# A change to a kernel

A Trainium2 kernel in Tile. Each change is traced through the code before it is run; then its result is given, and at the end why.

## The inputs

From the reference program:

~~~python
D_MODEL = 1024
BATCH = 1
SEQ = 128
DEPTH = 2
DEC_BATCH = 1
DEC_SEQ = 512
PAST_LEN = 128
GRID_W = 64
POOL_WIDTH = 256
POOL_GROUPS = 4
POOL_WINDOWS = (2, 4, 8, 16)
POOL_GROUP_DIM = POOL_WIDTH // POOL_GROUPS
CONV_WIDTH = 256
CONV_TAPS = 31
N_HEADS = 8
N_KV_HEADS = 2
HEAD_DIM = 64
Q_GROUP = N_HEADS // N_KV_HEADS
ATTN_WIDTH = N_HEADS * HEAD_DIM
KV_WIDTH = N_KV_HEADS * HEAD_DIM
MIX_WIDTH = POOL_WIDTH + CONV_WIDTH + ATTN_WIDTH
ATTN_OFFSET = POOL_WIDTH + 2 * CONV_WIDTH
IN_WIDTH = ATTN_OFFSET + ATTN_WIDTH + 2 * KV_WIDTH
WINDOW = 128
BLOCK = 128
D_FF = 2816
N_MOD = 9
ROPE_THETA = 10000.0
EPS = 1e-6
NEG_INF = -1e30
kernel_name = 'hymba_pool_conv_swa_macaron_dit_step'
_drawn_inputs = setup_inputs
def setup_inputs(seed: int = 0) -> dict:
    key = jax.random.key(seed)
    ks = jax.random.split(key, 26)
    D = D_MODEL
    def nrm(k, shape, s):
        return jax.random.normal(k, shape, jnp.float32) * s
    cache_shape = (DEC_BATCH, DEPTH, PAST_LEN, N_KV_HEADS, HEAD_DIM)
    return {
        'x_prompt': nrm(ks[0], (BATCH, SEQ, D), 1.0),
        'x_sample': nrm(ks[1], (DEC_BATCH, DEC_SEQ, D), 1.0),
        'cache_k': nrm(ks[2], cache_shape, 1.0),
        'cache_v': nrm(ks[3], cache_shape, 1.0),
        'c': nrm(ks[4], (DEC_BATCH, D), 1.0),
        'c_ctx': nrm(ks[5], (D,), 1.0),
        'mod_w': nrm(ks[6], (DEPTH, D, N_MOD * D), 0.5 * D ** -0.5),
        'mod_b': nrm(ks[7], (DEPTH, N_MOD * D), 0.02),
        'norm_g': 1.0 + nrm(ks[8], (DEPTH, 3, D), 0.02),
        'ffn1_wi': nrm(ks[9], (DEPTH, D, 2 * D_FF), D ** -0.5),
        'ffn1_wo': nrm(ks[10], (DEPTH, D_FF, D), D_FF ** -0.5),
        'ffn2_wi': nrm(ks[11], (DEPTH, D, 2 * D_FF), D ** -0.5),
        'ffn2_wo': nrm(ks[12], (DEPTH, D_FF, D), D_FF ** -0.5),
        'w_in': nrm(ks[13], (DEPTH, D, IN_WIDTH), D ** -0.5),
        'w_out': nrm(ks[14], (DEPTH, MIX_WIDTH, D), MIX_WIDTH ** -0.5),
        'pool_w': nrm(ks[15], (DEPTH, POOL_GROUPS, POOL_GROUP_DIM, POOL_GROUP_DIM), POOL_GROUP_DIM ** -0.5),
        'pool_scale': 1.0 + nrm(ks[16], (DEPTH, POOL_WIDTH), 0.1),
        'conv_dw': nrm(ks[17], (DEPTH, CONV_TAPS, CONV_WIDTH), CONV_TAPS ** -0.5),
        'conv_b': nrm(ks[18], (DEPTH, CONV_WIDTH), 0.02),
        'conv_norm_g': 1.0 + nrm(ks[19], (DEPTH, CONV_WIDTH), 0.02),
        'conv_pw': nrm(ks[20], (DEPTH, CONV_WIDTH, CONV_WIDTH), CONV_WIDTH ** -0.5),
        'q_norm_g': 1.0 + nrm(ks[21], (DEPTH, HEAD_DIM), 0.02),
        'k_norm_g': 1.0 + nrm(ks[22], (DEPTH, HEAD_DIM), 0.02),
        'sink': nrm(ks[23], (DEPTH, N_HEADS), 0.5),
    }
def setup_inputs(seed=0):
    import zlib
    import numpy as np
    out = dict(_drawn_inputs(seed))
    spreads = {}
    factors = {'cache_k': 4.528,
     'cache_v': 3.638,
     'norm_g': 2.832,
     'pool_scale': 2.871,
     'conv_b': 8.0,
     'conv_norm_g': 8.0,
     'q_norm_g': 8.0,
     'k_norm_g': 3.324,
     'sink': 8.0}
    for name, (base, spread) in spreads.items():
        noise = np.random.default_rng([zlib.crc32(name.encode()), seed]).standard_normal(out[name].shape)
        drawn = base * np.exp(spread * noise) if base else spread * noise
        out[name] = __import__('jax').numpy.asarray(drawn.astype(out[name].dtype))
    for name, factor in factors.items():
        out[name] = (out[name] * factor).astype(out[name].dtype)
    return out
~~~

## The kernel

This version passes the check below. Parts that the changes do not touch are left out, as marked.

~~~python
from contextlib import ExitStack
import numpy as np
import concourse.bass as bass
import concourse.tile as tile
from concourse import mybir
from concourse._compat import with_exitstack
F32 = mybir.dt.float32
F32R = mybir.dt.float32r
I32 = mybir.dt.int32
AF = mybir.ActivationFunctionType
ALU = mybir.AluOpType
PSUM = bass.MemoryType.PSUM
P = 128
D = 1024
KD = D // P
NLAT = 512
NCTX = 128
T = NLAT + NCTX
HALF = T // 2
DEPTH = 2
DFF = 2816
NH = DFF // P
EPS = 1e-6
TAPS = 31
GRID_W = 64
SEG = ((0, NLAT, 0), (NLAT, T, 1))
GROUPS = ((0, 6), (6, 12), (12, 18), (18, 22))
CPAD = TAPS // 2
CLEN = CPAD + NLAT + CPAD + NCTX + CPAD
COUT = NLAT + CPAD + NCTX
PPAD = 8
PLEN = PPAD + NLAT + PPAD + NCTX + PPAD
TMP = 688
FILL = (1,) * 20
FILL_MODS = ((5, 7, 6, 8), (1,), (5, 7, 6, 8))
BANKS = {"a": 3, "s": 2, "t": 1, "o": 1, "x": 1}
POOL_TAPS = 30
CONV_AT = 19
TAP_PLAN = ((1,) * 10 + (2,) * 10, (3,) * 10 + (0,) * 10)
EARLY = (2, 4)
PLAN = (0, 1, 0, 1, 0, 1, 0, 1, 0, 1, 0, 1, 0, 1, 0, 1, 0, 1, 0, 1)
WINDOWS = ((0, 3, 3), (0, 4, 1), (1, 4, 1), (2, 3, 0))
LTILE = (0, 1, 3, 4)
C_COS, C_SIN, C_MASK, C_EDGE, C_ID, C_SEL, C_W = 0, 512, 1024, 1792, 1872, 2000, 2002
C_N = 2004
def shape_constants():
    c = np.zeros((P, C_N), np.float32)
    t = np.arange(NLAT)
    inv = (10000.0 ** (-np.arange(0, 32, 2, dtype=np.float32) / np.float32(32))).astype(np.float32)
    for p in range(P):
        d = p % 64
        pos = (t // GRID_W if d < 32 else t % GRID_W).astype(np.float32)
        ang = pos * inv[d % 16]
        c[p, C_COS:C_COS + NLAT] = np.cos(ang)
        c[p, C_SIN:C_SIN + NLAT] = np.sin(ang) * (-1.0 if d % 32 < 16 else 1.0)
    q = np.arange(P)[:, None]
    k = np.arange(P)[None, :]
    c[:, C_MASK + 128:C_MASK + 256] = np.where(k >= q, 0.0, -1e30)
    c[:, C_MASK + 512:C_MASK + 640] = np.where(k <= q, 0.0, -1e30)
# ... lines 60 to 76 left out
def backbone(ctx: ExitStack, tc: tile.TileContext, ins, consts, y_prompt, y_sample, out_k, out_v):
    nc = tc.nc
    V, A, G, PE = nc.vector, nc.scalar, nc.gpsimd, nc.tensor
    one = ctx.enter_context(tc.tile_pool(name="one", bufs=1))
    wpool = ctx.enter_context(tc.tile_pool(name="w", bufs=2))
    work = ctx.enter_context(tc.tile_pool(name="work", bufs=2))
    psum = ctx.enter_context(tc.tile_pool(name="psum", bufs=2, space=PSUM))
    pair_no = [0]
    recent = {}
    use = {"pairs": ("aa", "ss", "at")}
    def bank(name, tag="o"):
        return psum.tile([P, 512], F32, tag=tag, name=name, bufs=BANKS[tag])
    def bank_pair(name):
        tags = use["pairs"][pair_no[0] % len(use["pairs"])]
        pair_no[0] += 1
        return bank(name + "_a", tags[0]), bank(name + "_b", tags[1])
    def tmp(name, n=T, dt=F32):
        return work.tile([P, n], dt, tag="tmp", name=name, padded_shape=[P, TMP], bufs=7)
    def half(name, n=512):
        return work.tile([P, n], F32, tag="S", name=name, padded_shape=[P, 512], bufs=7)
    def act(shape, dt, name):
        return work.tile(shape, dt, tag="act", name=name, bufs=9)
    def small(name, n):
        return work.tile([P, n], F32, tag="small", name=name, padded_shape=[P, 16], bufs=24)
    X = one.tile([P, KD, T], F32, name="X")
    con = one.tile([P, C_N], F32, name="con")
    nc.scalar.dma_start(out=con[:, C_ID:C_N], in_=consts[:, C_ID:C_N])
    ident = con[:, C_ID:C_ID + P]
    sel = con[:, C_SEL:C_SEL + 2]
    ones = one.tile([P, P], F32, name="ones")
    V.memset(ones, 1.0)
    def transposed(rows, name, srcs, queue):
        t = tmp(name + "_r", P)
        for r0, src in srcs:
            n = src.shape[0]
            queue.dma_start(out=t[r0:r0 + n, 0:src.shape[1]], in_=src)
        ps = bank(name + "_ps")
        PE.transpose(ps[:, :rows], t[:rows, :], ident[:rows, :rows])
        o = one.tile([P, rows], F32, name=name)
        V.tensor_copy(o, ps[:, :rows])
        return o
    cT = transposed(16, "cT", [
        (0, ins["c"].rearrange("b (k p) -> (b k) p", p=P)),
        (8, ins["c_ctx"].rearrange("(k p) -> k p", p=P)),
    ], nc.sync)
    C = one.tile([P, KD, 32], F32, name="C")
    V.memset(C, 0.0)
    for i in range(2):
        A.activation(out=C[:, :, i], in_=cT[:, 8 * i:8 * i + 8], func=AF.Silu)
    def bias_of(l, queue):
        return transposed(72, f"mod_b{l}", [(0, ins["mod_b"][l].rearrange("(r p) -> r p", p=P))], queue)
    mod_b = [bias_of(0, nc.scalar)]
    vec = transposed(60, "vec", [
        (0, ins["norm_g"].rearrange("l j (k p) -> (l j k) p", p=P)),
        (48, ins["pool_scale"].rearrange("l (k p) -> (l k) p", p=P)),
        (52, ins["conv_b"].rearrange("l (k p) -> (l k) p", p=P)),
        (56, ins["conv_norm_g"].rearrange("l (k p) -> (l k) p", p=P)),
    ], nc.scalar)
    par = {}
    def late_parameters():
        nc.gpsimd.dma_start(out=con[:, 0:C_ID], in_=consts[:, 0:C_ID])
        mod_b.append(bias_of(1, nc.gpsimd))
        par["taps"] = transposed(DEPTH * TAPS * 2, "taps", [(0, ins["conv_dw"].rearrange("l t (k p) -> (l t k) p", p=P))], nc.gpsimd)
        qkg = one.tile([P, 4], F32, name="qkg")
        for i, nm in enumerate(("q_norm_g", "k_norm_g")):
            for h in range(2):
                nc.gpsimd.dma_start(out=qkg[64 * h:64 * h + 64, 2 * i:2 * i + 2], in_=ins[nm].rearrange("l d -> d l"))
        sink = one.tile([P, 16], F32, name="sink")
        nc.gpsimd.dma_start(out=sink, in_=ins["sink"].rearrange("l h -> (l h)").partition_broadcast(P))
        nsink = one.tile([P, 16], F32, name="nsink")
        V.tensor_scalar(out=nsink, in0=sink, scalar1=-1.0, scalar2=None, op0=ALU.mult)
        par.update(qkg=qkg, sink=sink, nsink=nsink)
    for i in range(5):
        xt = act([P, D], F32, f"xt{i}")
        src = ins["x_sample"][0, i * P:(i + 1) * P, :] if i < 4 else ins["x_prompt"][0]
        nc.sync.dma_start(out=xt, in_=src)
        for q in range(2):
            ps = bank(f"xT{i}{q}", "ast"[(2 * i + q) % 3])
            for kk in range(4):
                k = 4 * q + kk
                PE.transpose(ps[:, kk * P:(kk + 1) * P], xt[:, k * P:(k + 1) * P], ident)
            V.tensor_copy(out=X[:, 4 * q:4 * q + 4, i * P:(i + 1) * P], in_=ps.rearrange("p (k t) -> p k t", k=4))
    modv = [one.tile([P, 9, KD, 2], F32, name=f"modv{l}") for l in range(DEPTH)]
    def modulation(l, v):
        st = {}
        def step(t):
            if t == 0:
                st["ps"] = bank(f"mod_{l}_{v}", "x")
            ps = st["ps"]
            raw = wpool.tile([P, 2, D], F32, tag="raw", name=f"mw_{l}_{v}_{t}", bufs=3)
            nc.sync.dma_start(
                out=raw,
                in_=ins["mod_w"][l, 2 * t * P:(2 * t + 2) * P, v * D:(v + 1) * D].rearrange("(k p) f -> p k f", p=P),
            )
            for kk in range(2):
                k = 2 * t + kk
                w = raw[:, kk, :].rearrange("p (j g c) -> p j g c", g=4, c=32)
                for g in range(4):
                    PE.matmul(ps[32 * g:32 * g + 32, 0:256], C[:, k, :], w[:, :, g, :], start=(k == 0), stop=(k == KD - 1))
            if t < 3:
                return
            mt = half(f"modT_{l}_{v}", 256)
            V.transpose(out=mt, in_=ps[:, 0:256])
            b = mod_b[l][:, v * KD:(v + 1) * KD].unsqueeze(2).to_broadcast([P, KD, 2])
            V.tensor_tensor(out=modv[l][:, v], in0=mt.rearrange("p (j c) -> p j c", c=32)[:, :, 0:2], in1=b, op=ALU.add)
        return [lambda t=t: step(t) for t in range(4)]
    def mod_steps(l, vs):
        return [f for v in vs for f in modulation(l, v)]
    def asmall(name):
        return work.tile([P, 2], F32, tag="asmall", name=name, bufs=16)
    def scale_of(l, j):
        a = small(f"a_{l}_{j}", 16)
        o = (l * 3 + j) * KD
        g = vec[:, o:o + KD].unsqueeze(2).to_broadcast([P, KD, 2])
        av = a.rearrange("p (k c) -> p k c", c=2)
        V.scalar_tensor_tensor(out=av, in0=modv[l][:, 3 * j + 1], scalar=1.0, in1=g, op0=ALU.add, op1=ALU.mult)
        return av
    def rsqrt(v, n, name):
        y = small(name + "_y", n)
        V.tensor_scalar(out=y.bitcast(I32), in0=v.bitcast(I32), scalar1=-0.5, scalar2=1597463007.0, op0=ALU.mult, op1=ALU.add)
        for i in range(3):
            w = small(f"{name}_w{i}", n)
            V.tensor_tensor(out=w, in0=y, in1=y, op=ALU.mult)
            V.scalar_tensor_tensor(out=w, in0=w, scalar=-0.5, in1=v, op0=ALU.mult, op1=ALU.mult)
            y2 = small(f"{name}_y{i}", n)
            V.scalar_tensor_tensor(out=y2, in0=w, scalar=1.5, in1=y, op0=ALU.add, op1=ALU.mult)
            y = y2
        return y
    def rstd_diag(acc, n, name):
        ps = bank(name + "_ss")
        for i in range(5):
            PE.matmul(ps[:, i:i + 1], acc[:, i * P:(i + 1) * P], ones[:, 0:1], start=True, stop=True)
        v = small(name + "_v", 5)
        V.tensor_scalar(out=v, in0=ps[:, 0:5], scalar1=1.0 / n, scalar2=EPS, op0=ALU.mult, op1=ALU.add)
        y = rsqrt(v, 5, name)
        dg = tmp(name + "_dg")
        dv = dg.rearrange("p (i c) -> p i c", c=P)
        V.tensor_tensor(out=dv, in0=ident.unsqueeze(1).to_broadcast([P, 5, P]), in1=y.unsqueeze(2).to_broadcast([P, 5, P]), op=ALU.mult)
        return dg
    def rstd_spread(dg, name, R):
        if R is None:
            R = work.tile([P, T], F32, tag="R", name=name, bufs=1)
        pbs = bank_pair(name)
        for s in range(2):
            pb = pbs[s]
            PE.matmul(pb[:, :HALF], ones, dg[:, s * HALF:(s + 1) * HALF], start=True, stop=True)
            A.activation(out=R[:, s * HALF:(s + 1) * HALF], in_=pb[:, :HALF], func=AF.Copy)
        return R
    def rstd_later(acc, n, name):
        R = []
        def get():
            if not R:
                R.append(rstd_spread(rstd_diag(acc, n, name), name, None))
            return R[0]
        return get
    def raw_tile(src, nk, name):
        raw = wpool.tile([P, nk, 256], F32, tag="raw", name=name, padded_shape=[P, KD, 256], bufs=3)
        nc.sync.dma_start(out=raw, in_=src.rearrange("(k p) f -> p k f", p=P))
        return raw
    def split_w(raw, nk, c, name):
        wh = wpool.tile([P, nk, P], F32R, tag="wh", name=name + "_h", padded_shape=[P, KD, P])
        wl = wpool.tile([P, nk, P], F32R, tag="wl", name=name + "_l", padded_shape=[P, KD, P])
        src = raw[:, :, c * P:(c + 1) * P]
        recent["act"] = A.activation(out=wh, in_=src, func=AF.Copy)
        V.tensor_tensor(out=wl, in0=src, in1=wh.bitcast(F32), op=ALU.subtract)
        return wh, wl
    def half_product(w, moving, nk, ps, lo, n):
        wh, wl = w
        for k in range(nk):
            h, l = moving(k)
            for i, (ww, xx) in enumerate(((wh, h), (wh, l), (wl, h))):
                PE.matmul(ps[:, :n], ww[:, k, :], xx[:, lo:lo + n], start=(k == 0 and i == 0), stop=(k == nk - 1 and i == 2))
    def product(w, moving, nk, extra, name, order=None):
        wh, wl = w
        pa, pb = bank_pair(name)
        nb = HALF + extra
        order = order or range(nk)
        for k in order:
            h, l = moving(k)
            for i, (ww, xx) in enumerate(((wh, h), (wh, l), (wl, h))):
                for ps, lo, n in ((pa, 0, HALF), (pb, HALF, nb)):
                    PE.matmul(ps[:, :n], ww[:, k, :], xx[:, lo:lo + n], start=(k == order[0] and i == 0), stop=(k == order[-1] and i == 2))
        return pa, pb
    def new_xa(name):
        return (work.tile([P, KD, T + 2], F32R, tag="xa", name=name + "_h"), work.tile([P, KD, T + 2], F32R, tag="xa", name=name + "_l"))
    def shift_cols(xa, l, j):
        h, lo = xa
        sh = modv[l][:, 3 * j]
        A.activation(out=h[:, :, T:T + 2], in_=sh, func=AF.Copy)
        V.tensor_tensor(out=lo[:, :, T:T + 2], in0=sh, in1=h[:, :, T:T + 2].bitcast(F32), op=ALU.subtract)
    def xa_chunk(xa, a, k):
        h, lo = xa
        for s, e, c in SEG:
            A.activation(out=h[:, k, s:e], in_=X[:, k, s:e], func=AF.Copy, scale=a[:, k, c:c + 1])
        for s, e, c in SEG:
            V.scalar_tensor_tensor(out=lo[:, k, s:e], in0=X[:, k, s:e], scalar=a[:, k, c:c + 1], in1=h[:, k, s:e].bitcast(F32), op0=ALU.mult, op1=ALU.subtract)
    def sq_chunk(acc, k, name):
        if k == 0:
            A.activation(out=acc, in_=X[:, 0, :], func=AF.Square)
        else:
            s = tmp(name)
            A.activation(out=s, in_=X[:, k, :], func=AF.Square)
            G.tensor_tensor(out=acc, in0=acc, in1=s, op=ALU.add)
    def xa_moving(xa):
        return lambda k: (xa[0][:, k, :], xa[1][:, k, :])
    def scaled(pa, pb, R, name):
        R = R()
        t = tmp(name + "_t")
        b = small(name + "_b", 2)
        V.tensor_copy(b, pb[:, HALF:HALF + 2])
        V.tensor_tensor(out=t[:, :HALF], in0=pa[:, :HALF], in1=R[:, :HALF], op=ALU.mult)
        recent["dve"] = V.tensor_tensor(out=t[:, HALF:], in0=pb[:, :HALF], in1=R[:, HALF:], op=ALU.mult)
        return t, b
    def residual(pa, pb, m, gate):
        for ps, o, s, e, c in ((pa, 0, 0, HALF, 0), (pb, HALF, HALF, NLAT, 0), (pb, HALF, NLAT, T, 1)):
            V.scalar_tensor_tensor(out=X[:, m, s:e], in0=ps[:, s - o:e - o], scalar=gate[:, m, c:c + 1], in1=X[:, m, s:e], op0=ALU.mult, op1=ALU.add)
    def gate_of(l, j, f):
        g = small(f"gate_{l}_{j}", 16)
        gv = g.rearrange("p (k c) -> p k c", c=2)
        V.tensor_scalar(out=gv, in0=modv[l][:, 3 * j + 2], scalar1=f, scalar2=None, op0=ALU.mult)
        return gv
    def ffn(l, j, xa, R, wi, wo, gate, after, fill, head=None):
        hid = {}
        def more():
            if fill:
                fill.pop(0)()
        def pair(p):
            sg = []
            for part in range(2):
                first = head if p + part == 0 else None
                if not first:
                    raw = raw_tile(wi[:, part * DFF + p * 256:part * DFF + (p + 1) * 256], KD, f"wi{l}{j}_{p}_{part}")
                more()
                for c in range(2):
                    nm = f"f{l}{j}_{p}_{part}{c}"
                    pa, pb = first[c] if first else product(split_w(raw, KD, c, nm), xa_moving(xa), KD, 2, nm)
                    t, b = scaled(pa, pb, R, nm)
                    if part == 0:
                        s = work.tile([P, T], F32, tag="sg", name=nm + "_s", padded_shape=[P, TMP], bufs=3)
                        for s0, e0, cc in SEG:
                            A.activation(out=s[:, s0:e0], in_=t[:, s0:e0], func=AF.Silu, bias=b[:, cc:cc + 1])
                        sg.append(s)
                    else:
                        for s0, e0, cc in SEG:
                            V.scalar_tensor_tensor(out=t[:, s0:e0], in0=t[:, s0:e0], scalar=b[:, cc:cc + 1], in1=sg[c][:, s0:e0], op0=ALU.add, op1=ALU.mult)
                        h = act([P, 2, T], F32R, nm + "_h")
                        A.activation(out=h[:, 0, :], in_=t, func=AF.Copy)
                        V.tensor_tensor(out=h[:, 1, :], in0=t, in1=h[:, 0, :].bitcast(F32), op=ALU.subtract)
                        hid[2 * p + c] = h
        def out_group(gi):
            lo, hi = GROUPS[gi]
            for mp in range(4):
                raw = raw_tile(wo[lo * P:hi * P, mp * 256:(mp + 1) * 256], hi - lo, f"wo{l}{j}_{gi}_{mp}")
                more()
                for c in range(2):
                    m = 2 * mp + c
                    nm = f"o{l}{j}_{gi}_{m}"
                    w = split_w(raw, hi - lo, c, nm)
                    pa, pb = product(w, lambda k: (hid[lo + k][:, 0, :], hid[lo + k][:, 1, :]), hi - lo, 0, nm)
                    residual(pa, pb, m, gate() if callable(gate) else gate)
                    if gi == len(GROUPS) - 1:
                        after(m)
        done = 0
        for p in range(NH // 2):
            pair(p)
            if done < len(GROUPS) and 2 * (p + 1) >= min(GROUPS[done][1] + 2, NH):
                out_group(done)
                done += 1
        while done < len(GROUPS):
            out_group(done)
            done += 1
    def mixer(l, xa, R, fill):
# ... lines 349 to 351 left out
        late = []
        def catch_up():
            while late:
                late.pop(0)()
        def u_chunks(col, name):
            raw = raw_tile(w_in[:, col:col + 256], KD, f"win{l}_{name}")
            for c in range(2):
                nm = f"u{l}_{name}{c}"
                w = split_w(raw, KD, c, nm)
                pa, pb = product(w, mv, KD, 2, nm)
                r = scaled(pa, pb, R, nm)
                catch_up()
                yield r
        def add_bias(t, b):
            for s, e, cc in SEG:
                V.tensor_scalar(out=t[:, s:e], in0=t[:, s:e], scalar1=b[:, cc:cc + 1], scalar2=None, op0=ALU.add)
        def head_stats(sq, ps):
            for i in range(5):
                PE.matmul(ps[:, 2 * i:2 * i + 2], sq[:, i * P:(i + 1) * P], sel, start=True, stop=True)
        def rope(t, dst, name):
            sh = half(name + "_sh", NLAT)
            V.stream_shuffle(out=sh, in_=t[:, :NLAT], mask=list(range(16, 32)) + list(range(16)))
            G.tensor_tensor(out=sh, in0=sh, in1=con[:, C_SIN:C_SIN + NLAT], op=ALU.mult)
            G.tensor_tensor(out=t[:, :NLAT], in0=t[:, :NLAT], in1=con[:, C_COS:C_COS + NLAT], op=ALU.mult)
            for s, ap in dst:
                n = ap.shape[1]
                V.tensor_tensor(out=ap, in0=t[:, s:s + n], in1=sh[:, s:s + n], op=ALU.add)
        def split(h, lo, src):
            A.activation(out=h, in_=src, func=AF.Copy)
            V.tensor_tensor(out=lo, in0=src, in1=h.bitcast(F32), op=ALU.subtract)
        mix = {}
        VS = work.tile([P, 6, 2, 64], F32, tag="VS", name=f"VS{l}", bufs=1)
        KC = work.tile([P, 2, 2, P], F32R, tag="KC", name=f"KC{l}", bufs=1)
        KS = [act([P, 2, T], F32R, f"KS{l}{g}") for g in range(2)]
        def keys(kt, kb, vt, vb):
            add_bias(kt, kb)
            add_bias(vt, vb)
            ksq = tmp(f"ksq{l}")
            A.activation(out=ksq, in_=kt, func=AF.Square)
            ps = bank(f"k{l}_st")
            head_stats(ksq, ps)
            kv_ = small(f"kv_{l}", 10)
            V.tensor_scalar(out=kv_, in0=ps[:, :10], scalar1=1.0 / 64, scalar2=EPS, op0=ALU.mult, op1=ALU.add)
            rk = rsqrt(kv_, 10, f"rk{l}").rearrange("p (i h) -> p i h", h=2)
            yield
            pk = bank_pair(f"rkb{l}")
            for h in range(2):
                dg = tmp(f"rkd{l}{h}")
                V.tensor_tensor(out=dg.rearrange("p (i c) -> p i c", c=P), in0=ident.unsqueeze(1).to_broadcast([P, 5, P]),
                                in1=rk[:, :, h:h + 1].to_broadcast([P, 5, P]), op=ALU.mult)
                for s in range(2):
                    PE.matmul(pk[s][64 * h:64 * h + 64, :HALF], ones[:, 0:64], dg[:, s * HALF:(s + 1) * HALF], start=True, stop=True)
            for s in range(2):
                V.scalar_tensor_tensor(out=kt[:, s * HALF:(s + 1) * HALF], in0=kt[:, s * HALF:(s + 1) * HALF], scalar=qkg[:, 2 + l:3 + l],
                                       in1=pk[s][:, :HALF], op0=ALU.mult, op1=ALU.mult)
            ps = bank(f"kc{l}")
            PE.transpose(ps[:, 0:P], kt[:, NLAT:T], ident)
            knew = half(f"knew{l}", P)
            A.activation(out=knew, in_=ps[:, 0:P], func=AF.Copy)
            nc.sync.dma_start(out=out_k[0, l].rearrange("s h d -> s (h d)"), in_=knew)
            cv = half(f"cv{l}", 256)
            nc.sync.dma_start(out=cv[:, 0:P], in_=ins["cache_k"][0, l].rearrange("s h d -> s (h d)"))
            nc.sync.dma_start(out=cv[:, P:2 * P], in_=ins["cache_v"][0, l].rearrange("s h d -> s (h d)"))
            pv = bank_pair(f"vT{l}")
            for i in range(5):
                PE.transpose(pv[i // 4][:, (i % 4) * P:(i % 4 + 1) * P], vt[:, i * P:(i + 1) * P], ident)
            vnew = half(f"vnew{l}", P)
            A.activation(out=vnew, in_=pv[1][:, 0:P], func=AF.Copy)
            nc.sync.dma_start(out=out_v[0, l].rearrange("s h d -> s (h d)"), in_=vnew)
            for ti, src in ((0, pv[0][:, 0:256]), (3, pv[0][:, 256:512]), (5, vnew), (2, cv[:, P:2 * P])):
                n = src.shape[1] // P
                A.activation(out=VS[:, ti:ti + n], in_=src.rearrange("p (i g d) -> p i g d", i=n, g=2), func=AF.Copy)
            yield
            kf = tmp(f"kf{l}")
            rope(kt, [(0, kf[:, 0:256]), (256, kf[:, 384:640])], f"kr{l}")
            ps = bank(f"ckT{l}")
            PE.transpose(ps[:, 0:P], cv[:, 0:P], ident)
            A.activation(out=kf[:, 256:384], in_=ps[:, 0:P], func=AF.Copy)
            for g in range(2):
                r, o = slice(64 * g, 64 * g + 64), slice(64 - 64 * g, 128 - 64 * g)
                for dst, src in ((lambda i: KS[g][:, i, :], kf), (lambda i: KC[:, g, i, :], kt[:, NLAT:T])):
                    A.activation(out=dst(0)[r], in_=src[r], func=AF.Copy)
                    A.activation(out=dst(0)[o], in_=src[r], func=AF.Copy)
                    V.tensor_tensor(out=dst(1)[r], in0=src[r], in1=dst(0)[r].bitcast(F32), op=ALU.subtract)
                    A.activation(out=dst(1)[o], in_=dst(1)[r].bitcast(F32), func=AF.Copy)
        sig = []
        def conv_gate():
            for c, (t, b) in enumerate(u_chunks(512, "cg")):
                hb = small(f"cgb{l}{c}", 2)
                V.tensor_scalar(out=hb, in0=b, scalar1=0.5, scalar2=None, op0=ALU.mult)
                for s, e, cc in SEG:
                    A.activation(out=t[:, s:e], in_=t[:, s:e], func=AF.Tanh, scale=0.5, bias=hb[:, cc:cc + 1])
                V.tensor_scalar(out=t, in0=t, scalar1=0.5, scalar2=0.5, op0=ALU.mult, op1=ALU.add)
                sig.append(t)
                yield
        glu = []
        def conv_value():
            for c, (t, b) in enumerate(u_chunks(256, "ca")):
                g = tmp(f"glu{l}{c}", CLEN)
                for o in (0, CPAD + NLAT, CLEN - CPAD):
                    G.memset(g[:, o:o + CPAD], 0.0)
                for s, e, cc in SEG:
                    o = CPAD + s + (CPAD if cc else 0)
                    V.scalar_tensor_tensor(out=g[:, o:o + e - s], in0=t[:, s:e], scalar=b[:, cc:cc + 1], in1=sig[c][:, s:e], op0=ALU.add, op1=ALU.mult)
                glu.append(g)
                yield
        QS, rq = {}, {}
        ys = [work.tile([P, COUT], F32, tag="sg", name=f"cy{l}{c}", padded_shape=[P, TMP], bufs=3) for c in range(2)]
        todo = [list(range(TAPS)), list(range(TAPS))]
        def conv_taps(c, n, behind=None):
            for tp in todo[c][:n]:
                y = ys[c]
                wt = taps[:, (l * TAPS + tp) * 2 + c:(l * TAPS + tp) * 2 + c + 1]
                src = glu[c][:, tp:tp + COUT]
                with tc.issue_after(behind.ins) if behind is not None else ExitStack():
                    if tp == 0:
                        V.tensor_scalar(out=y, in0=src, scalar1=wt, scalar2=vec[:, 52 + 2 * l + c:53 + 2 * l + c], op0=ALU.mult, op1=ALU.add)
                    elif c == 0 or tp > POOL_TAPS:
                        V.scalar_tensor_tensor(out=y, in0=src, scalar=wt, in1=y, op0=ALU.mult, op1=ALU.add)
                    else:
                        m = work.tile([P, COUT], F32, tag="sg", name=f"cm{l}{tp}", padded_shape=[P, TMP], bufs=3)
                        A.activation(out=m, in_=src, func=AF.Copy, scale=wt)
                        G.tensor_tensor(out=y, in0=y, in1=m, op=ALU.add)
            del todo[c][:n]
        def query_heads(t, c):
# ... lines 477 to 487 left out
            rp = work.tile([P, 10], F32, tag="rqp", name=f"rqp{l}{c}", bufs=4)
            V.tensor_scalar(out=rp, in0=r, scalar1=0.125, scalar2=None, op0=ALU.mult)
            rq[c] = rp
            Q = act([P, 2, T], F32R, f"QS{l}{c}")
# ... lines 492 to 495 left out
            QS[c] = Q
        def queries(qp):
            for c2, (t, b) in enumerate(u_chunks(768 + 256 * qp, f"q{qp}")):
                add_bias(t, b)
                late.append(lambda t=t, c=2 * qp + c2: query_heads(t, c))
                yield
        def pooling():
            pws = wpool.tile([P, 2, P], F32, tag="raw", name=f"pw{l}", padded_shape=[P, KD, 256], bufs=3)
            G.memset(pws, 0.0)
            for j in range(4):
                r = slice(64 * (j % 2), 64 * (j % 2) + 64)
                nc.sync.dma_start(out=pws[r, j // 2, r], in_=ins["pool_w"][l, j])
            pw = split_w(pws, 2, 0, f"pw{l}")
            parts = []
            def sums(c, u):
                sa, sb = tmp(f"pa{l}{c}", PLEN), tmp(f"pb{l}{c}", PLEN)
                G.tensor_tensor(out=sa[:, 1:PLEN], in0=u[:, 0:PLEN - 1], in1=u[:, 1:PLEN], op=ALU.add)
                if c == 0:
                    G.tensor_tensor(out=sb[64:128, 2:PLEN - 1], in0=sa[64:128, 1:PLEN - 2], in1=sa[64:128, 3:PLEN], op=ALU.add)
                    A.activation(out=sb[0:64, 2:PLEN - 1], in_=sa[0:64, 2:PLEN - 1], func=AF.Copy)
                else:
                    G.tensor_tensor(out=sb[:, 2:PLEN - 1], in0=sa[:, 1:PLEN - 2], in1=sa[:, 3:PLEN], op=ALU.add)
                    G.tensor_tensor(out=sa[:, 4:PLEN - 3], in0=sb[:, 2:PLEN - 5], in1=sb[:, 6:PLEN - 1], op=ALU.add)
                    A.activation(out=sb[0:64, 8:PLEN - 8], in_=sa[0:64, 8:PLEN - 8], func=AF.Copy)
                    G.tensor_tensor(out=sb[64:128, 8:PLEN - 8], in0=sa[64:128, 4:PLEN - 12], in1=sa[64:128, 12:PLEN - 4], op=ALU.add)
                e0 = C_EDGE + 40 * c
                for o, n, eo in ((PPAD, 8, 0), (NLAT, 24, 8), (PLEN - 16, 8, 32)):
                    V.tensor_tensor(out=sb[:, o:o + n], in0=sb[:, o:o + n], in1=con[:, e0 + eo:e0 + eo + n], op=ALU.mult)
                pooled = tmp(f"pp{l}{c}")
                for s, e, cc in SEG:
                    o = PPAD + s + (PPAD if cc else 0)
                    V.scalar_tensor_tensor(out=pooled[:, s:e], in0=sb[:, o:o + e - s], scalar=con[:, C_W + c:C_W + c + 1], in1=u[:, o:o + e - s], op0=ALU.mult, op1=ALU.subtract)
                ph, pl = tmp(f"ph{l}{c}", dt=F32R), tmp(f"plo{l}{c}", dt=F32R)
                split(ph, pl, pooled)
                parts.append((ph, pl))
            for c, (t, b) in enumerate(u_chunks(0, "pl")):
                u = tmp(f"pu{l}{c}", PLEN)
                for o in (0, PPAD + NLAT, PLEN - PPAD):
                    G.memset(u[:, o:o + PPAD], 0.0)
                for s, e, cc in SEG:
                    o = PPAD + s + (PPAD if cc else 0)
                    V.tensor_scalar(out=u[:, o:o + e - s], in0=t[:, s:e], scalar1=b[:, cc:cc + 1], scalar2=None, op0=ALU.add)
                late.append(lambda c=c, u=u: sums(c, u))
                yield
            catch_up()
            for c, (ph, pl) in enumerate(parts):
                w = (pw[0][:, c:c + 1, :], pw[1][:, c:c + 1, :])
                pa, pb = product(w, lambda k: (ph, pl), 1, 0, f"po{l}{c}")
                m = act([P, 2, T], F32R, f"mixp{l}{c}")
                psc = vec[:, 48 + 2 * l + c:49 + 2 * l + c]
                for ps, o in ((pa, 0), (pb, HALF)):
                    A.activation(out=m[:, 0, o:o + HALF], in_=ps[:, :HALF], func=AF.Copy, scale=psc)
                    V.scalar_tensor_tensor(out=m[:, 1, o:o + HALF], in0=ps[:, :HALF], scalar=psc, in1=m[:, 0, o:o + HALF].bitcast(F32), op0=ALU.mult, op1=ALU.subtract)
                mix[c] = (m[:, 0, :], m[:, 1, :])
                yield
        def early_taps():
            for cc, e in enumerate(("dve", "act")):
                conv_taps(cc, EARLY[cc], recent[e])
        def convolution():
            cacc, csq, ca = tmp(f"cacc{l}", COUT), tmp(f"csq{l}", COUT), tmp(f"ca{l}")
            A.activation(out=cacc, in_=ys[0], func=AF.Square)
            A.activation(out=csq, in_=ys[1], func=AF.Square)
            for s, e, cc in SEG:
                o = s + (CPAD if cc else 0)
                G.tensor_tensor(out=ca[:, s:e], in0=cacc[:, o:o + e - s], in1=csq[:, o:o + e - s], op=ALU.add)
            yield
            dg = rstd_diag(ca, 256.0, f"rc{l}")
            yield
            RC = rstd_spread(dg, f"rc{l}", tmp(f"RC{l}"))
            cw_raw = wpool.tile([P, 2, 256], F32, tag="raw", name=f"cpw{l}", padded_shape=[P, KD, 256], bufs=3)
            nc.sync.dma_start(out=cw_raw, in_=ins["conv_pw"][l].rearrange("(k p) f -> p k f", p=P))
            hs = []
            for c in range(2):
                z = ys[c]
                for s, e, cc in SEG:
                    o = s + (CPAD if cc else 0)
                    V.tensor_tensor(out=z[:, s:e], in0=ys[c][:, o:o + e - s], in1=RC[:, s:e], op=ALU.mult)
                z = z[:, :T]
                hg = small(f"chg{l}{c}", 1)
                V.tensor_scalar(out=hg, in0=vec[:, 56 + 2 * l + c:57 + 2 * l + c], scalar1=0.5, scalar2=None, op0=ALU.mult)
                th = tmp(f"cth{l}{c}")
                A.activation(out=th, in_=z, func=AF.Tanh, scale=hg)
                V.scalar_tensor_tensor(out=z, in0=th, scalar=1.0, in1=z, op0=ALU.add, op1=ALU.mult)
                hh, hl = tmp(f"ch{l}{c}", dt=F32R), tmp(f"cl{l}{c}", dt=F32R)
                A.activation(out=hh, in_=z, func=AF.Copy, scale=hg)
                V.scalar_tensor_tensor(out=hl, in0=z, scalar=hg, in1=hh.bitcast(F32), op0=ALU.mult, op1=ALU.subtract)
                hs.append((hh, hl))
                yield
            for c in range(2):
                w = split_w(cw_raw, 2, c, f"cpw{l}{c}")
                pa, pb = product(w, lambda k: hs[k], 2, 0, f"cp{l}{c}")
                mh, ml = tmp(f"mch{l}{c}", dt=F32R), tmp(f"mcl{l}{c}", dt=F32R)
                for ps, o in ((pa, 0), (pb, HALF)):
                    split(mh[:, o:o + HALF], ml[:, o:o + HALF], ps[:, :HALF])
                mix[2 + c] = (mh, ml)
                yield
        def unit(c, blk, m):
# ... lines 593 to 619 left out
            for hd in range(2):
                V.tensor_scalar(out=sl[hd], in0=sl[hd], scalar1=lsum[:, hd:hd + 1], scalar2=None, op0=ALU.mult)
                ps = bank(f"{nm}t{hd}", "t")
                for j in range(nt):
                    PE.transpose(ps[:, j * P:(j + 1) * P], sl[hd][:, j * P:(j + 1) * P], ident)
                i_act = A.activation(out=sl[hd], in_=ps[:, :n], func=AF.Copy)
            po = bank(f"{nm}o", "o")
            for j in range(nt):
                for hd in range(2):
                    PE.matmul(po[64 * hd:64 * hd + 64, 0:P], VS[:, 5 if ctx_ else t0 + j, g, :], sl[hd][:, j * P:(j + 1) * P], start=(j == 0), stop=(j == nt - 1))
            cs = slice(blk * P, (blk + 1) * P)
            split(m[:, 0, cs], m[:, 1, cs], po[:, 0:P])
            return i_dve, i_act
        def out_chunks(ks, part, then):
            g2 = None
            for mp in range(4):
                raw = wpool.tile([P, 4, 256], F32, tag="raw", name=f"wout{l}_{part}_{mp}", padded_shape=[P, KD, 256], bufs=3)
                for i, k in enumerate(ks):
                    if i % 2 == 0:
                        src = ins["w_out"][l][k * P:(k + 2) * P, mp * 256:(mp + 1) * 256]
                        nc.sync.dma_start(out=raw[:, i:i + 2, :], in_=src.rearrange("(k p) f -> p k f", p=P))
                for c in range(2):
                    m = 2 * mp + c
                    nm = f"p{l}_{part}_{m}"
                    w = split_w(raw, 4, c, nm)
                    pa, pb = product(w, lambda i: mix[ks[i]], 4, 0, nm)
                    g2 = g2 or gate_of(l, 1, 1.0)
                    residual(pa, pb, m, g2)
                    catch_up()
                    then(m)
                    yield
        for _ in conv_gate():
            pass
        for _ in conv_value():
            pass
        kv = []
        for tb in u_chunks(1280, "kv"):
            kv += tb
            early_taps()
        k_steps = keys(*kv)
        next(k_steps)
        for _ in queries(0):
            early_taps()
            next(k_steps, None)
        next(k_steps, None)
        use["pairs"] = ("aa",)
        def background():
            yield from queries(1)
            yield from pooling()
            yield from out_chunks([0, 1, 4, 5], 0, lambda m: None)
        bg = background()
        i = 0
        for c in range(4):
            m = act([P, 2, T], F32R, f"mixa{l}{c}")
            mix[4 + c] = (m[:, 0, :], m[:, 1, :])
            for blk in range(5):
                behind = unit(c, blk, m)
                for _ in range(FILL[i]):
                    if fill:
                        fill.pop(0)()
                for cc in range(2):
                    conv_taps(cc, TAP_PLAN[cc][i], behind[cc])
                if i == CONV_AT:
                    for cc in range(2):
                        conv_taps(cc, TAPS, behind[cc])
                    conv = convolution()
                if i >= CONV_AT:
                    next(conv, None)
                for _ in range(PLAN[i]):
                    next(bg)
                i += 1
        for _ in conv:
            next(bg, None)
        for _ in bg:
            pass
        use["pairs"] = ("aa", "ss", "at")
        while fill:
            fill.pop(0)()
        a, xa2, acc = prepare(l, 2, f"xa{l}2")
        def then(m):
            xa_chunk(xa2, a, m)
            sq_chunk(acc, m, f"sq{l}2_{m}")
        for _ in out_chunks([6, 7, 2, 3], 1, then):
            pass
        return a, xa2, acc
    def prepare(l, j, name, shift=True):
        a = scale_of(l, j)
        xa = new_xa(name)
        if shift:
            shift_cols(xa, l, j)
        acc = tmp(name + "_acc")
        return a, xa, acc
    for f in mod_steps(0, (1,)):
        f()
    a, xa, acc = prepare(0, 0, "xa00", shift=False)
    raw = raw_tile(ins["ffn1_wi"][0][:, 0:256], KD, "wi00_0_0")
    ws = [split_w(raw, KD, c, f"f00_0_0{c}") for c in range(2)]
    for k in range(KD):
        sq_chunk(acc, k, f"sq00_{k}")
    for k in range(KD):
        xa_chunk(xa, a, k)
    head = [bank_pair(f"f00_0_0{c}") for c in range(2)]
    for w, ps in zip(ws, head):
        half_product(w, xa_moving(xa), KD, ps[0], 0, HALF)
    for f in mod_steps(0, (0,)):
        f()
    shift_cols(xa, 0, 0)
    for w, ps in zip(ws, head):
        half_product(w, xa_moving(xa), KD, ps[1], HALF, HALF + 2)
    R = rstd_later(acc, float(D), "r00")
    for l in range(DEPTH):
        last = l == DEPTH - 1
        st = {}
        def after1(m, l=l, st=st):
            if m == 0:
                st["a"], st["xa"], st["acc"] = prepare(l, 1, f"xa{l}1")
            xa_chunk(st["xa"], st["a"], m)
            sq_chunk(st["acc"], m, f"sq{l}1_{m}")
        fill = [late_parameters] + mod_steps(0, [v for v in (2, 4, 3, 5, 7, 6, 8) if v not in FILL_MODS[0]]) if l == 0 else []
        g1 = {}
        def gate1(l=l, g1=g1):
            if "g" not in g1:
                g1["g"] = gate_of(l, 0, 0.5)
            return g1["g"]
        ffn(l, 0, xa, R, ins["ffn1_wi"][l], ins["ffn1_wo"][l], gate1, after1, fill, head if l == 0 else None)
        R = rstd_later(st["acc"], float(D), f"r{l}1")
        a, xa, acc = mixer(l, st["xa"], R, mod_steps(0, FILL_MODS[0]) + mod_steps(1, FILL_MODS[1]) if l == 0 else mod_steps(1, FILL_MODS[2]))
        R = rstd_later(acc, float(D), f"r{l}2")
        st = {}
        def after2(m, l=l, st=st, last=last):
            if not last:
                if m == 0:
                    st["a"], st["xa"], st["acc"] = prepare(l + 1, 0, f"xa{l + 1}0")
                xa_chunk(st["xa"], st["a"], m)
                sq_chunk(st["acc"], m, f"sq{l + 1}0_{m}")
                return
            ps = bank_pair(f"y{m}")
            for i in range(5):
                PE.transpose(ps[i // 4][:, (i % 4) * P:(i % 4 + 1) * P], X[:, m, i * P:(i + 1) * P], ident)
            ysb = tmp(f"ysb{m}")
            A.activation(out=ysb[:, 0:512], in_=ps[0], func=AF.Copy)
            V.tensor_copy(out=ysb[:, 512:640], in_=ps[1][:, 0:P])
            nc.sync.dma_start(out=y_sample[0, :, m * P:(m + 1) * P].rearrange("(i p) f -> p i f", p=P), in_=ysb[:, 0:512].rearrange("p (i f) -> p i f", f=P))
            nc.scalar.dma_start(out=y_prompt[0, :, m * P:(m + 1) * P], in_=ysb[:, 512:640])
        fill = [] if last else mod_steps(l + 1, [v for v in (1, 0, 2, 4, 3, 5, 7, 6, 8) if v not in FILL_MODS[1] + FILL_MODS[2]])
        g3 = gate_of(l, 2, 0.5)
        ffn(l, 2, xa, R, ins["ffn2_wi"][l], ins["ffn2_wo"][l], g3, after2, fill)
        if not last:
            xa, acc = st["xa"], st["acc"]
            R = rstd_later(acc, float(D), f"r{l + 1}0")
_INS = ["x_prompt", "x_sample", "cache_k", "cache_v", "c", "c_ctx", "mod_w", "mod_b", "norm_g", "ffn1_wi", "ffn1_wo", "ffn2_wi", "ffn2_wo",
        "w_in", "w_out", "pool_w", "pool_scale", "conv_dw", "conv_b", "conv_norm_g", "conv_pw", "q_norm_g", "k_norm_g", "sink"]
_OUTS = [((1, NCTX, D), "float32"), ((1, NLAT, D), "float32"), ((1, DEPTH, NCTX, 2, 64), "float32"), ((1, DEPTH, NCTX, 2, 64), "float32")]
def kernel(**inputs):
# ... lines 774 to 777 left out
    for name in _INS:
        a = np.ascontiguousarray(inputs[name])
        arrays[f"in_{name}_dram"] = a
        args[name] = nc.dram_tensor(f"in_{name}_dram", a.shape, mybir.dt.from_np(a.dtype), kind="ExternalInput").ap()
    con = shape_constants()
    arrays["in_shape_constants_dram"] = con
    con_ap = nc.dram_tensor("in_shape_constants_dram", con.shape, F32, kind="ExternalInput").ap()
    outs = [nc.dram_tensor(f"out_{i}_dram", shape, mybir.dt.from_np(np.dtype(dtype)), kind="ExternalOutput").ap() for i, (shape, dtype) in enumerate(_OUTS)]
# ... lines 786 to 790 left out
~~~

## The check

Each version is built for the chip and then run in the instruction-level simulator with its race detector on. The run must end, and the outputs must be finite and agree with the reference within bounds. A version can fail by a data race, a semaphore race, a deadlock, NaN or inf, wrong values, a read of memory that it has not written, or a refusal by the build. The simulator fills memory that was never written with NaN and refuses most reads of bytes that still belong to an earlier tile. Tile gives a tile its slot at its first write; tiles of one tag take their slots in the order in which the code first writes them, while other ready work may be reordered; a deadlock over slots is found when the kernel is built.

## Change 1, to the kernel above

~~~diff
--- before.py
+++ after.py
@@ -35,9 +35,10 @@
 FILL_MODS = ((5, 7, 6, 8), (1,), (5, 7, 6, 8))
 BANKS = {"a": 3, "s": 2, "t": 1, "o": 1, "x": 1}
 POOL_TAPS = 30
-CONV_AT = 19
+CONV_AT = 14
 TAP_PLAN = ((1,) * 10 + (2,) * 10, (3,) * 10 + (0,) * 10)
-EARLY = (2, 4)
+ORDER, BEHIND = ("kv", "q0", "cg", "ca"), ("q1", "pl")
+EARLY = {}
 PLAN = (0, 1, 0, 1, 0, 1, 0, 1, 0, 1, 0, 1, 0, 1, 0, 1, 0, 1, 0, 1)
 WINDOWS = ((0, 3, 3), (0, 4, 1), (1, 4, 1), (2, 3, 0))
 LTILE = (0, 1, 3, 4)
@@ -95,7 +96,7 @@
     def half(name, n=512):
         return work.tile([P, n], F32, tag="S", name=name, padded_shape=[P, 512], bufs=7)
     def act(shape, dt, name):
-        return work.tile(shape, dt, tag="act", name=name, bufs=9)
+        return work.tile(shape, dt, tag="act", name=name, padded_shape=[P, 2, T] if len(shape) == 3 else [P, 2 * T], bufs=9)
     def small(name, n):
         return work.tile([P, n], F32, tag="small", name=name, padded_shape=[P, 16], bufs=24)
     X = one.tile([P, KD, T], F32, name="X")
@@ -146,16 +147,19 @@
         nsink = one.tile([P, 16], F32, name="nsink")
         V.tensor_scalar(out=nsink, in0=sink, scalar1=-1.0, scalar2=None, op0=ALU.mult)
         par.update(qkg=qkg, sink=sink, nsink=nsink)
-    for i in range(5):
+    def load_x(i):
         xt = act([P, D], F32, f"xt{i}")
-        src = ins["x_sample"][0, i * P:(i + 1) * P, :] if i < 4 else ins["x_prompt"][0]
-        nc.sync.dma_start(out=xt, in_=src)
+        nc.sync.dma_start(out=xt, in_=ins["x_sample"][0, i * P:(i + 1) * P, :] if i < 4 else ins["x_prompt"][0])
+        return xt
+    def place_x(i, xt):
         for q in range(2):
             ps = bank(f"xT{i}{q}", "ast"[(2 * i + q) % 3])
             for kk in range(4):
                 k = 4 * q + kk
                 PE.transpose(ps[:, kk * P:(kk + 1) * P], xt[:, k * P:(k + 1) * P], ident)
             V.tensor_copy(out=X[:, 4 * q:4 * q + 4, i * P:(i + 1) * P], in_=ps.rearrange("p (k t) -> p k t", k=4))
+    for i in range(3):
+        place_x(i, load_x(i))
     modv = [one.tile([P, 9, KD, 2], F32, name=f"modv{l}") for l in range(DEPTH)]
     def modulation(l, v):
         st = {}
@@ -233,9 +237,10 @@
         raw = wpool.tile([P, nk, 256], F32, tag="raw", name=name, padded_shape=[P, KD, 256], bufs=3)
         nc.sync.dma_start(out=raw, in_=src.rearrange("(k p) f -> p k f", p=P))
         return raw
-    def split_w(raw, nk, c, name):
-        wh = wpool.tile([P, nk, P], F32R, tag="wh", name=name + "_h", padded_shape=[P, KD, P])
-        wl = wpool.tile([P, nk, P], F32R, tag="wl", name=name + "_l", padded_shape=[P, KD, P])
+    def w_pair(nk, name):
+        return [wpool.tile([P, nk, P], F32R, tag=t, name=f"{name}_{t}", padded_shape=[P, KD, P]) for t in ("wh", "wl")]
+    def split_w(raw, nk, c, name, tiles=None):
+        wh, wl = tiles or w_pair(nk, name)
         src = raw[:, :, c * P:(c + 1) * P]
         recent["act"] = A.activation(out=wh, in_=src, func=AF.Copy)
         V.tensor_tensor(out=wl, in0=src, in1=wh.bitcast(F32), op=ALU.subtract)
@@ -264,11 +269,11 @@
         sh = modv[l][:, 3 * j]
         A.activation(out=h[:, :, T:T + 2], in_=sh, func=AF.Copy)
         V.tensor_tensor(out=lo[:, :, T:T + 2], in0=sh, in1=h[:, :, T:T + 2].bitcast(F32), op=ALU.subtract)
-    def xa_chunk(xa, a, k):
+    def xa_chunk(xa, a, k, seg=SEG):
         h, lo = xa
-        for s, e, c in SEG:
+        for s, e, c in seg:
             A.activation(out=h[:, k, s:e], in_=X[:, k, s:e], func=AF.Copy, scale=a[:, k, c:c + 1])
-        for s, e, c in SEG:
+        for s, e, c in seg:
             V.scalar_tensor_tensor(out=lo[:, k, s:e], in0=X[:, k, s:e], scalar=a[:, k, c:c + 1], in1=h[:, k, s:e].bitcast(F32), op0=ALU.mult, op1=ALU.subtract)
     def sq_chunk(acc, k, name):
         if k == 0:
@@ -303,13 +308,14 @@
         def pair(p):
             sg = []
             for part in range(2):
-                first = head if p + part == 0 else None
-                if not first:
+                if head and p == 0:
+                    raw = raws[part]
+                else:
                     raw = raw_tile(wi[:, part * DFF + p * 256:part * DFF + (p + 1) * 256], KD, f"wi{l}{j}_{p}_{part}")
                 more()
                 for c in range(2):
                     nm = f"f{l}{j}_{p}_{part}{c}"
-                    pa, pb = first[c] if first else product(split_w(raw, KD, c, nm), xa_moving(xa), KD, 2, nm)
+                    pa, pb = head.pop(0) if head else product(split_w(raw, KD, c, nm), xa_moving(xa), KD, 2, nm)
                     t, b = scaled(pa, pb, R, nm)
                     if part == 0:
                         s = work.tile([P, T], F32, tag="sg", name=nm + "_s", padded_shape=[P, TMP], bufs=3)
@@ -548,9 +554,6 @@
                     V.scalar_tensor_tensor(out=m[:, 1, o:o + HALF], in0=ps[:, :HALF], scalar=psc, in1=m[:, 0, o:o + HALF].bitcast(F32), op0=ALU.mult, op1=ALU.subtract)
                 mix[c] = (m[:, 0, :], m[:, 1, :])
                 yield
-        def early_taps():
-            for cc, e in enumerate(("dve", "act")):
-                conv_taps(cc, EARLY[cc], recent[e])
         def convolution():
             cacc, csq, ca = tmp(f"cacc{l}", COUT), tmp(f"csq{l}", COUT), tmp(f"ca{l}")
             A.activation(out=cacc, in_=ys[0], func=AF.Square)
@@ -648,24 +651,29 @@
                     catch_up()
                     then(m)
                     yield
-        for _ in conv_gate():
-            pass
-        for _ in conv_value():
-            pass
-        kv = []
-        for tb in u_chunks(1280, "kv"):
-            kv += tb
-            early_taps()
-        k_steps = keys(*kv)
-        next(k_steps)
-        for _ in queries(0):
-            early_taps()
-            next(k_steps, None)
-        next(k_steps, None)
+        k_steps = []
+        def key_value():
+            kv = []
+            for tb in u_chunks(1280, "kv"):
+                kv += tb
+                yield
+            k_steps.append(keys(*kv))
+            next(k_steps[0])
+        pieces = {"cg": conv_gate, "ca": conv_value, "kv": key_value, "q0": lambda: queries(0), "q1": lambda: queries(1), "pl": pooling}
+        for nm in ORDER:
+            for _ in pieces[nm]():
+                if nm in EARLY:
+                    for cc, e in enumerate(("dve", "act")):
+                        conv_taps(cc, EARLY[nm][cc], recent[e])
+                if k_steps and nm != "kv":
+                    next(k_steps[0], None)
+        catch_up()
+        next(k_steps[0], None)
+        next(k_steps[0], None)
         use["pairs"] = ("aa",)
         def background():
-            yield from queries(1)
-            yield from pooling()
+            for nm in BEHIND:
+                yield from pieces[nm]()
             yield from out_chunks([0, 1, 4, 5], 0, lambda m: None)
         bg = background()
         i = 0
@@ -712,20 +720,33 @@
     for f in mod_steps(0, (1,)):
         f()
     a, xa, acc = prepare(0, 0, "xa00", shift=False)
-    raw = raw_tile(ins["ffn1_wi"][0][:, 0:256], KD, "wi00_0_0")
-    ws = [split_w(raw, KD, c, f"f00_0_0{c}") for c in range(2)]
+    raws = [raw_tile(ins["ffn1_wi"][0][:, 0:256], KD, "wi00_0_0")]
+    xts = [load_x(i) for i in (3, 4)]
+    raws.append(raw_tile(ins["ffn1_wi"][0][:, DFF:DFF + 256], KD, "wi00_0_1"))
+    for k in range(KD):
+        xa_chunk(xa, a, k, ((0, HALF, 0),))
+    head = []
+    for c in range(3):
+        nm = f"f00_0_{c // 2}{c % 2}"
+        tiles = [act([P, D], F32R, nm + t).rearrange("p (k c) -> p k c", c=P) for t in "hl"] if c == 2 else None
+        head.append((split_w(raws[c // 2], KD, c % 2, nm, tiles), bank_pair(nm)))
+        if c < 2:
+            half_product(head[c][0], xa_moving(xa), KD, head[c][1][0], 0, HALF)
+        if c == 0:
+            for i, xt in zip((3, 4), xts):
+                place_x(i, xt)
+    for k in range(KD):
+        xa_chunk(xa, a, k, ((HALF, NLAT, 0), (NLAT, T, 1)))
+    for f in mod_steps(0, (0,)):
+        f()
     for k in range(KD):
         sq_chunk(acc, k, f"sq00_{k}")
-    for k in range(KD):
-        xa_chunk(xa, a, k)
-    head = [bank_pair(f"f00_0_0{c}") for c in range(2)]
-    for w, ps in zip(ws, head):
-        half_product(w, xa_moving(xa), KD, ps[0], 0, HALF)
-    for f in mod_steps(0, (0,)):
-        f()
+    for i, c in ((1, 0), (1, 1), (0, 2), (1, 2)):
+        half_product(head[c][0], xa_moving(xa), KD, head[c][1][i], i * HALF, HALF)
     shift_cols(xa, 0, 0)
-    for w, ps in zip(ws, head):
-        half_product(w, xa_moving(xa), KD, ps[1], HALF, HALF + 2)
+    for w, (pa, pb) in head:
+        half_product(w, xa_moving(xa), KD, pb[:, HALF:HALF + 2], T, 2)
+    head = [ps for w, ps in head]
     R = rstd_later(acc, float(D), "r00")
     for l in range(DEPTH):
         last = l == DEPTH - 1
~~~

### Trace

1. Hunks in the diff's order.
 - Constants: `CONV_AT` 19 to 14; new `ORDER`, `BEHIND`; `EARLY = {}`.
 - `act`: explicit `padded_shape`, tag "act", 9 slots.
 - X loading: split into `load_x` and `place_x`; only tiles 0 to 2 are placed at once. PSUM tags a, s, t.
 - `w_pair`/`split_w`: optional `tiles` in place of tags wh, wl.
 - `xa_chunk`: optional `seg`.
 - `ffn.pair`: `head.pop(0)` for as long as `head` lasts; `raws[part]` for p = 0.
 - `early_taps` removed; mixer pieces driven by `ORDER` and `BEHIND`.
 - Start: three head products instead of two, tiles 3 and 4 placed between them, and the two shift columns as a separate 2-wide product. Tags raw, wh, wl, act, a, s, t.

2. `act` padding: does it grow? A [P, 2, T] fp32 tile has 2·640·4 = 5120 bytes, and [P, D] is padded to 2·T = 1280 elements, also 5120. The largest tile of the tag was already 5120, so nothing grows.

3. X loading: are columns of X read before they are written? `place_x(0..2)` fill columns 0 to 383. The first new reader is `xa_chunk(xa, a, k, ((0, HALF, 0),))`, columns 0 to 319. The second, `((HALF, NLAT, 0), (NLAT, T, 1))`, reads 320 to 639 and comes after `place_x(i, xt)` for 3 and 4. `sq_chunk` reads all of X after that too. This closes.

4. The head's third weights: `act([P, D], F32R, nm + t).rearrange("p (k c) -> p k c", c=P)` gives [128, 8, 128], the shape of `src`. An activation writes wh and a Vector subtract writes wl; both are SBUF operands. The tag then holds xt3, xt4 and these two, 4 of 9 slots. This closes.

5. wh, wl and raw: head 0 and head 1 hold both wh and both wl slots until the 2-wide products. Nothing splits into those tags in between, since c = 2 uses act. raw has 3 slots: `raws[0]` ends after two splits, while `raws[1]` stays until the fourth product's split. The four `mw_0_0_*` loads have two slots left to turn over. This closes.

6. The 2-wide product: `pb[:, HALF:HALF + 2]` with lo = T, n = 2 covers bank columns 320 and 321, and the moving operand is columns 640 and 641 of xa. Its first matmul has `start=True` in the bank that already holds the finished columns 0 to 319. By the Trainium skill's PSUM page, that clears bits over the whole bank but leaves data that the matmul does not write. The 320-wide group is already finished, so clearing its bits costs nothing. `shift_cols` writes xa columns 640 and 641 before, and comes after `mod_steps(0, (0,))`. This closes.

7. PSUM tags at the start. `BANKS = {"a": 3, "s": 2, "t": 1, "o": 1, "x": 1}` is 8 banks in all. `use["pairs"]` is ("aa", "ss", "at"), and `pair_no` is still 0 here: `transposed` takes `bank` with "o", `modulation` takes "x", and `place_x` calls `bank` directly.
 - c = 0: pair 0, a and a.
 - c = 1: pair 1, s and s.
 - c = 2: pair 2, a and t.
 `place_x(3)` uses indices 6 % 3 = 0 and 7 % 3 = 1, tags a and s; `place_x(4)` uses 8 % 3 = 2 and 9 % 3 = 0, tags t and a.

8. Does `place_x` jam with the heads? First writes on tag a in code order: head 0's pa, xT30, xT41, head 0's pb in `(1, 0)`, head 2's pa in `(0, 2)`. xT30 and xT41 are copied out with `V.tensor_copy`, which depends on nothing later, so they free up. On s: xT31, then head 1's pa and pb. On t: xT40, then head 2's pb. All fit.

9. After the four `half_product` calls and the 2-wide loop, live tiles are a: head 0 pa, head 0 pb, head 2 pa (3 of 3); s: 2 of 2; t: 1 of 1. What frees them? Only `scaled(pa, pb, R, nm)` reads them.

10. In `pair(0)`, part 0, `more()` runs `late_parameters`, whose transposes use tag "o", so no a, s or t bank is touched. Then `head.pop(0)` gives head 0 and `scaled` begins with `R = R()`. That is the first call of `rstd_later(acc, float(D), "r00")`: `rstd_diag` takes "o", and `rstd_spread` calls `pbs = bank_pair(name)`. `pair_no` is 3, and 3 % 3 = 0, so the tags are a and a.

11. Can the first matmul into `pb` of r00 get an a slot? The three a slots belong to head 0's pa and pb and head 2's pa. Head 0's pa is released after `V.tensor_tensor(out=t[:, :HALF], in0=pa[:, :HALF], in1=R[:, :HALF], op=ALU.mult)`. That reads R, and R is written by `A.activation(out=R[...], in_=pb[:, :HALF], func=AF.Copy)`, which reads r00's bank. Head 0's pb waits likewise on `R[:, HALF:]`, and its early `V.tensor_copy(b, ...)` is not its last reader. Head 2's pa waits for its own `scaled`, also on R. The circle is closed.

12. Could reordering avoid it? Tiles of one tag are first written in code order, so r00's bank cannot come before head 2's pa. The s and t banks are held by the same need for R, so even the six a, s and t banks together offer no free one. The earlier code had two heads, on a, a and s, s, and R's pair number 2 took a and t, which were free. The third head took exactly those.

13. The remaining places. `ORDER` makes "kv" run first, so `k_steps[0]` exists before the q0 loop steps it, and `catch_up()` follows the loop. `EARLY = {}` makes the early-tap branch idle. With `CONV_AT = 14` the remaining taps are issued at i = 14, after "ca" has filled `glu`. `unit` and `query_heads` are partly left out, so the later tmp pressure is not settled from the print; all of this lies behind step 11.

14. Ranking: the shift product, the split X loads and the borrowed act tiles close. The slot cycle on PSUM tag a is met in the first FFN pair and holds on every schedule. The forecast is that slot allocation finds a deadlock when the kernel is built.

Verdict before the run: it deadlocks (chance of passing: 3 in 100).

### Result

The version deadlocked.

~~~text
DeadlockException: Deadlock detected!
Tile f00_1_01_wh_804 (needed by I-806, InstActivation from kernel.py::245) is waiting for a slot of tag 'wh' of pool 'w' (bufs=2); all of that tag's slots are held by f00_0_11_wh_666, f00_1_00_wh_742.
Tile f00_0_11_a_670 (needed by I-672, InstMatmult from kernel.py::263) is waiting for a slot of tag 's' of pool 'psum' (bufs=2); all of that tag's slots are held by f00_0_01_a_273, f00_0_01_b_274.
Tile f00_1_00_b_747 (needed by I-749, InstMatmult from kernel.py::263) is waiting for a slot of tag 't' of pool 'psum' (bufs=1); all of that tag's slots are held by f00_0_10_b_304.
Tile r00_a_623 (needed by I-625, InstMatmult from kernel.py::226) is waiting for a slot of tag 'a' of pool 'psum' (bufs=3); all of that tag's slots are held by f00_0_00_a_219, f00_0_00_b_220, f00_0_10_a_303.
Tile mw_0_2_3_1008 (needed by I-1009, InstDMACopy from kernel.py::171) is waiting for a slot of tag 'raw' of pool 'w' (bufs=3); all of that tag's slots are held by wi00_1_0_730, wi00_1_1_866, wi00_2_0_1006.
If the tiles on a line above must be live at the same time, raise bufs= for their tag or give some of them another tag.
  line 807, in kernel: with tile.TileContext(nc, schedule_with_timeline_sim=True) as tc:
~~~

## Trying a fix

Steps 10 to 12 found it: `r00_a` waits on tag a, whose three slots are held by `f00_0_00_a`, `f00_0_00_b` and `f00_0_10_a`. The waits on s, t, wh and raw queue behind it. The repair must give r00 banks outside the heads' six; o and x are free there.

~~~diff
--- before.py
+++ after.py
@@ -218,8 +218,8 @@
         V.tensor_tensor(out=dv, in0=ident.unsqueeze(1).to_broadcast([P, 5, P]), in1=y.unsqueeze(2).to_broadcast([P, 5, P]), op=ALU.mult)
         return dg
-    def rstd_spread(dg, name, R):
+    def rstd_spread(dg, name, R, tags=None):
         if R is None:
             R = work.tile([P, T], F32, tag="R", name=name, bufs=1)
-        pbs = bank_pair(name)
+        pbs = [bank(f"{name}_{t}", t) for t in tags] if tags else bank_pair(name)
         for s in range(2):
             pb = pbs[s]
@@ -227,9 +227,9 @@
             A.activation(out=R[:, s * HALF:(s + 1) * HALF], in_=pb[:, :HALF], func=AF.Copy)
         return R
-    def rstd_later(acc, n, name):
+    def rstd_later(acc, n, name, tags=None):
         R = []
         def get():
             if not R:
-                R.append(rstd_spread(rstd_diag(acc, n, name), name, None))
+                R.append(rstd_spread(rstd_diag(acc, n, name), name, None, tags))
             return R[0]
         return get
@@ -748,5 +748,5 @@
         half_product(w, xa_moving(xa), KD, pb[:, HALF:HALF + 2], T, 2)
     head = [ps for w, ps in head]
-    R = rstd_later(acc, float(D), "r00")
+    R = rstd_later(acc, float(D), "r00", "ox")
     for l in range(DEPTH):
         last = l == DEPTH - 1
~~~

The o bank is free once `rstd_diag` has copied its sums. The x bank is free because `mod_0_0` has finished and `mod_0_2` starts only in part 1. R then needs no head bank, and `f00_0_11` takes head 0's two a slots. Later pairs shift by one, which each place tolerates. The risk is a second fault in the reordered mixer, whose `unit` and `query_heads` are partly unprinted; the counts of tmp, sg and raw look no tighter. Chance of passing: 79 in 100.

The patched version passed the check.

The run confirms that r00 fits in o and x and that the reordered mixer passes the check; the patched version was not run on a chip. The patch cures the fault and keeps all three heads. Banks outside the heads' six are one repair and not, as the try has it, the only one: r00 could also be computed before the third head fills its a and t banks. With the patch, `mod_0_2` can take tag x only once r00's second half is copied out. No other place needs mending. No run tested the mixer hunks alone, so they are not proven separately.

## Why change 1 failed

The rule: a tile waits for a slot of its own tag, as `BANKS` and the message show, and a slot comes back only after its tile's last use, read or write. A value that all the holders' readers need must therefore get its banks before the holders fill its tag, or have banks outside theirs. Before the change, two heads left one `a` and the `t` free, and r00's draw, then the third, took exactly those.

On a chip. The build stops while the instructions are being ordered, so no program exists and nothing reaches a chip.

The trace in hindsight. The forecast was right, by the right cause. Steps 7, 10 and 11 decided it, and step 12 adds why two heads were safe; all four hold. Step 13 left later tmp pressure open because `unit` and `query_heads` are partly left out. The failed build does not reach that question, but the patched version, which keeps the same mixer order, shows that it fits.

To carry over. When a change keeps more product results in PSUM before a value they all need is first computed, count the banks per tag that remain for that value's own tiles, following the rotating pair counter to its next draw.
